# A change to a kernel

A Trainium2 kernel in raw Bass. Each change is traced through the code before it is run; then its result is given, and at the end why.

## The inputs

From the reference program:

~~~python
D_MODEL = 1024
BATCH = 1
SEQ = 256
DEPTH = 1
N_MEM = 256
NORM_EPS = 1e-6
NEG_INF = -1e30
RWKV_HEADS = 8
RWKV_HEAD_DIM = 64
RWKV_WIDTH = RWKV_HEADS * RWKV_HEAD_DIM
DECAY_LORA = 64
ICLR_LORA = 64
GATE_LORA = 128
RWKV_COLS = 3 * RWKV_WIDTH + DECAY_LORA + ICLR_LORA + GATE_LORA
RWKV_SPLITS = [RWKV_WIDTH, 2 * RWKV_WIDTH, 3 * RWKV_WIDTH, 3 * RWKV_WIDTH + DECAY_LORA, 3 * RWKV_WIDTH + DECAY_LORA + ICLR_LORA]
LN_X_EPS = 64e-5
KK_EPS = 1e-12
MOBA_HEADS = 8
MOBA_HEAD_DIM = 64
MOBA_WIDTH = MOBA_HEADS * MOBA_HEAD_DIM
MOBA_BLOCK = 256
MOBA_TOP_BLOCKS = 3
Q_CHUNK = 64
REL_BUCKETS = 32
REL_MAX_DISTANCE = 4096
N_BRANCHES = 2
IN_COLS = RWKV_COLS + 3 * MOBA_WIDTH + N_BRANCHES * D_MODEL
XATTN_HEADS = 4
XATTN_HEAD_DIM = 128
XATTN_WIDTH = XATTN_HEADS * XATTN_HEAD_DIM
N_GROUPS = 4
EXPERTS_PER_GROUP = 8
N_EXPERTS = N_GROUPS * EXPERTS_PER_GROUP
TOP_K_EXPERTS = 2
D_EXPERT = 512
MOE_BLOCK = 128
DEPTH_2 = 2
N_RET_HEADS = 4
RET_HEAD_DIM = 128
CHUNK = 128
def setup_inputs(seed=0):
    out = dict(first_inputs(seed))
    for name, value in second_inputs(seed + 1).items():
        if name != "x":
            out[name + "_2"] = value
    return out
def setup_inputs(seed=0):
    import zlib
    import numpy as np
    out = dict(_drawn_inputs(seed))
    spreads = {}
    factors = {'mem_norm': 3.395,
     'k_k': 2.808,
     'ln_x_w': 2.684,
     'norm_xattn': 3.407,
     'ret_norm_g_2': 2.804,
     'conv_b_pw1_2': 8.0,
     'conv_b_dw_2': 6.048,
     'conv_ln_b_2': 25.699,
     'conv_b_pw2_2': 7.709,
     'norm_ffn': 2.99,
     'pool_scale_2': 2.913,
     'conv_ln_g_2': 2.824}
    for name, (base, spread) in spreads.items():
        noise = np.random.default_rng([zlib.crc32(name.encode()), seed]).standard_normal(out[name].shape)
        drawn = base * np.exp(spread * noise) if base else spread * noise
        out[name] = jnp.asarray(drawn.astype(out[name].dtype))
    for name, factor in factors.items():
        out[name] = (out[name] * factor).astype(out[name].dtype)
    return out
~~~

## The kernel

This version passes the check below. Parts that the changes do not touch are left out, as marked.

~~~python
import math
from contextlib import ExitStack
import numpy as np
import concourse.bass as bass
from concourse import mybir
F32 = mybir.dt.float32
F32R = mybir.dt.float32r
I32 = mybir.dt.int32
U32 = mybir.dt.uint32
ALU = mybir.AluOpType
ACT = mybir.ActivationFunctionType
AX_X = mybir.AxisListType.X
P = 128
D = 1024
T = 256
KT = D // P
NORM_EPS = 1e-6
N_PAIR = 4
HD = 64
N_CHUNK = T // HD
RW_TILES = 14
LN_X_EPS = 64e-5
KK_EPS = 1e-12
DECAY_C = math.exp(-0.5)
LEVELS = 6
A_HEADS = 8
A_SCALE = 64 ** -0.5
NEG = -1e30
REL_BUCKETS = 32
REL_MAX = 4096
X_HEADS = 4
X_SCALE = 128 ** -0.5
N_EXP = 32
QUAD = 4
N_QUAD = N_EXP // QUAD
SLOTS = P // QUAD
# ... lines 37 to 42 stand in the diff
POOL_PAD = 16
TAPS = 31
DIAG_PARTS = [slice(i, min(i + 8, TAPS)) for i in range(0, TAPS, 8)]
V_TILES = 5
D_FF = 2816
FF_CHUNK = 256
FF_STEPS = D_FF // FF_CHUNK
EPS2 = 1e-6
ROUND = 1.5 * 2.0 ** 23
TWO_PI_PARTS = (6.28125, 0.00193500518798828125, 2 * math.pi - 6.28125 - 0.00193500518798828125)
PI_BELOW = 3.1415925
SLAB = 2048
RING = 12
RING_A = 4
REGION = 1024
CF = {}
_n = 0
for _name, _w in (("ident", P), ("blk", P), ("tri", P), ("m_strict", HD), ("m_incl", HD), ("reset", T),
                  ("iota", P), ("group", N_EXP), ("invfreq", HD), ("rcount", 4 * POOL_PAD),
                  ("onehot", 384), ("flip", P)):
    CF[_name] = (_n, _w)
    _n += _w
CF_COLS = _n
VECTORS = (("mem_norm", 8), ("norm_mix", 8), ("norm_xattn", 8), ("norm_ffn", 8), ("tshift_mu", 14),
           ("decay_w0", 4), ("iclr_a0", 4), ("k_k", 4), ("k_a", 4), ("r_k", 4), ("ln_x_w", 4), ("ln_x_b", 4),
           ("mixer_norm_g_2", 16), ("ffn_norm_g_2", 16), ("ret_norm_g_2", 4), ("pool_scale_2", 4),
           ("conv_b_pw1_2", 16), ("conv_b_dw_2", 8), ("conv_ln_g_2", 8), ("conv_ln_b_2", 8))
COL = {}
# ... lines 71 to 75 left out
_n += KT * TAPS
# ... lines 77 to 94 left out
    return sum(engine in s[2] for s in STEPS[:STEP_NO[name] + 1])
# ... lines 96 to 105 left out
def shape_constants():
# ... lines 107 to 121 left out
    put("group", np.tile(np.arange(N_EXP) // 8 * 1.0, (P, 1)))
    put("invfreq", np.tile(np.float32(10000.0) ** (-np.arange(HD, dtype=np.float32) / np.float32(HD)), (P, 1)))
    t1 = np.arange(1, POOL_PAD + 1, dtype=np.float32)
# ... lines 125 to 138 left out
def build(nc, a, out):
    ctx = ExitStack()
    with ctx:
        def sb(name, shape, dt=F32):
            return ctx.enter_context(nc.sbuf_tensor(name, shape, dt))
        def sem(name):
            return ctx.enter_context(nc.semaphore(name))
        with ExitStack() as first_name:
            arena, xn, hT = (first_name.enter_context(nc.sbuf_tensor(name, shape, F32)) for name, shape in (
                ("arena", [P, 40 * REGION]),
                ("xn", [P, 2 * D]),
                ("hT", [P, KT, T])))
        pairs_r = [sb(f"pair_r{i}", [P, 2 * REGION], F32R) for i in range(20)]
# ... lines 152 to 163 left out
        def region(i, n=1):
            return arena[:, i * REGION:(i + n) * REGION]
# ... lines 166 to 178 left out
        uT = arena[:, 8 * REGION:8 * REGION + RW_TILES * (T + 1)].rearrange("p (j t) -> p j t", j=RW_TILES)
        mixT = arena[:, 12 * REGION:12 * REGION + RW_TILES * T].rearrange("p (j t) -> p j t", j=RW_TILES)
# ... lines 181 to 250 left out
        rq, rk = rows2(30), rows2(31)
        q2T, k2T = wide(32), wide(33)
        scT = region(34, 2)[:, 0:RET_HEADS * 384].rearrange("p (h c) -> p h c", h=RET_HEADS)
        ang, angn, sin2, cos2 = (memT[:].rearrange("p k t -> p (k t)")[:, 1280 + P * i:1280 + P * (i + 1)]
                                 .rearrange("p (a f) -> p a f", a=2) for i in range(4))
        oT2, dO, sqO = region(30), region(31), region(24)
        upool = memT[:].rearrange("p k t -> p (k t)")[:, 0:4 * (T + POOL_PAD)].rearrange("p (g t) -> p g t", g=4)
        xn_flat = xn.rearrange("p a n -> p (a n)")
        pool_a = xn_flat[:, 0:4 * (T + POOL_PAD)].rearrange("p (g t) -> p g t", g=4)
        pool_b = xn_flat[:, 4 * (T + POOL_PAD):7 * (T + POOL_PAD)].rearrange("p (g t) -> p g t", g=3)
        pool_y = wide(28)
        catT = region(32, 2).rearrange("p (k t) -> p k t", k=KT)
        def region_r(i, n=1):
            o = i % 2 * REGION
            return pairs_r[i // 2][:, o:o + n * REGION]
        ff_s = region(24).rearrange("p (b n) -> p b n", b=2)
        ff_hi, ff_lo = (region_r(i).rearrange("p (b n) -> p b n", b=2) for i in (25, 28))
        slab_hi = [[region_r(i, 2) for i in order] for order in ((26, 30, 34, 32), (30, 34, 32, 26))]
        def slab_lo(slot):
            return region_r(2 * slot, 2)
        def by_tile(i):
            return region(i, 2).rearrange("p (k t) -> p k t", k=KT)
        uconv = region(24, 3)[:, 0:KT * (T + TAPS - 1)].rearrange("p (k t) -> p k t", k=KT)
        gconv, conv, dconv, sqconv = by_tile(27), by_tile(30), by_tile(32), by_tile(34)
        rconv = memT[:, 0, :]
        diag = region(32, 4)[:, 0:TAPS * P].rearrange("p (j c) -> p j c", j=TAPS)
        s_const = sem("s_const")
        s_cols = sem("s_cols")
# ... lines 279 to 285 stand in the diff
        s_act = sem("s_act")
        s_relin = sem("s_relin")
        s_ssq = sem("s_ssq")
        s_rms = sem("s_rms")
        s_xn = sem("s_xn")
        s_hTp = sem("s_hTp")
        s_hTa = sem("s_hTa")
        s_hTv = sem("s_hTv")
        s_unit = sem("s_unit")
        s_uev = sem("s_uev")
        s_step = sem("s_step")
        s_stepA = sem("s_stepA")
        s_stepV = sem("s_stepV")
        s_mix = sem("s_mix")
        s_lora = sem("s_lora")
        s_sq = sem("s_sq")
        s_cum = sem("s_cum")
        s_exp = sem("s_exp")
        s_rkr = sem("s_rkr")
        s_own = sem("s_own")
        s_ops = sem("s_ops")
        s_sqY = sem("s_sqY")
        s_x = sem("s_x")
        s_rel = sem("s_rel")
        s_relv = sem("s_relv")
        s_reld = sem("s_reld")
        s_rell = sem("s_rell")
        s_toep = sem("s_toep")
# ... lines 314 to 337 left out
        s_flag = sem("s_flag")
# ... lines 339 to 344 left out
        s_grp = sem("s_grp")
# ... lines 346 to 370 left out
        s_pad = sem("s_pad")
# ... lines 372 to 400 left out
        s_glu = sem("s_glu")
# ... lines 402 to 412 left out
        s_fin = sem("s_fin")
        s_out = sem("s_out")
        s_sp = sem("s_sp")
        def kmajor(w, k0, nk, c0, nc_):
            return w.rearrange("(k p) n -> p k n", p=P)[:, k0:k0 + nk, c0:c0 + nc_]
        static_a = []
        def chunk(w, c0, width=512):
            return [(kmajor(w, 4 * h, 4, c0, width), 4, width) for h in range(2)]
        w_in = a["w_in"][0]
        for c0 in (0, 512, 1024):
            static_a += chunk(w_in, c0)
        static_a += chunk(w_in, 1536, 256)
        for c0 in range(1792, 5376, 512):
            static_a += chunk(w_in, c0)
        for c0 in (0, 512):
            static_a += chunk(a["w_kv_x"][0], c0)
        for h in range(2):
            static_a += [(kmajor(a[n][0], 0, 4, 512 * h, 512), 4, 512) for n in ("w_o_rwkv", "w_o_moba")]
        for c0 in (0, 512):
            static_a += chunk(a["w_out"][0], c0)
        static_a += chunk(a["w_q_x"][0], 0)
        for h in range(2):
            static_a.append((kmajor(a["w_o_x"][0], 0, 4, 512 * h, 512), 4, 512))
        NA = len(static_a)
        assert NA % RING_A == 2
        def slot_a(i):
            return (i + 2) % RING_A
        def use_a(i):
# ... lines 441 to 449 stand in the diff
        for c0 in (0, 512, 2048, 1024, 1536):
            static_b += chunk(ret_in, c0)
        for c0 in (0, 512):
            static_b += chunk(a["mix_w_out_2"][0], c0)
        def feed_forward_slabs(l):
            slabs = []
            for s in range(FF_STEPS):
                c0 = s * FF_CHUNK
                slabs += [(kmajor(a[n][l], 0, KT, c0, FF_CHUNK), KT, FF_CHUNK)
                          for n in ("ffn_w_gate_2", "ffn_w_up_2")]
                slabs.append((kmajor(a["ffn_w_down_2"][l], 2 * s, 2, 0, D), 2, D))
            return slabs
        ff_first = [N_MOE + len(static_b)]
        static_b += feed_forward_slabs(0)
        for c0 in (0, D, 512, D + 512):
            static_b += chunk(a["conv_w_pw1_2"][0], c0)
        for c0 in (0, 512):
            static_b += chunk(a["conv_w_pw2_2"][0], c0)
        ff_first.append(N_MOE + len(static_b))
        static_b += feed_forward_slabs(1)
        def ff_slab(l, s, i, q):
            j = ff_first[l] + 3 * s + i
            return slot_b(j), 16 * (q + use_b(j))
        def ff_order(s, i):
            if i == 2:
                return 3 * s + (4 if s < FF_STEPS - 1 else 2)
            return 3 * s - 1 + i if s else i
        def slot_of(i):
            return slot_a(i) if i < NA else slot_b(N_MOE + i - NA)
        def use_of(i):
            return use_a(i) if i < NA else use_b(N_MOE + i - NA)
        def turn_no(u):
            return u - (u > 4)
# ... lines 483 to 489 stand in the diff
        block = ctx.enter_context(nc.Block())
        freed = []
        @block.gpsimd
        def _(pool):
            pool.memset(uT[:, :, 0:1], 0.0).then_inc(s_zero, 1)
            for dst, value in ((eps_kk, KK_EPS), (eps_ln, LN_X_EPS), (eps_2, EPS2)):
                pool.memset(dst, value).then_inc(s_eps, 1)
            pool.memset(zeros[:], 0.0).then_inc(s_eps, 1)
            pool.memset(ones[:], 1.0).then_inc(s_eps, 1)
            pool.wait_ge(s_const, 16)
            for i, m in enumerate((Xm, XT)):
                for h in range(2):
                    pool.wait_ge(s_zero, 1 + 2 * i + h)
                    o = 64 * h
                    pool.tensor_copy(m[o:o + 64, :].rearrange("p (g s) -> p g s", s=HD),
                                     ident[o:o + 64, o:o + 64].unsqueeze(1).broadcast_to([64, 16, HD])
                                     ).then_inc(s_zero, 1)
            pool.wait_ge(s_relv, 2)
            pool.dma_start(rel_dram, rel_row).then_inc(s_reld, 16)
            pool.wait_ge(s_reld, 16)
            pool.wait_ge(s_step, filled("G"))
            with nc.allow_non_contiguous_dma(reason="overlapping rows"):
                pool.dma_start(toe_f, bass.AP(rel_dram.tensor, 0, [[1, P], [384, A_HEADS], [1, T]])
                               ).then_inc(s_rell, 16)
            pool.wait_ge(s_x, 8)
# ... lines 515 to 523 stand in the diff
            pool.memset(uconv[:, :, 0:TAPS - 1], 0.0).then_inc(s_pad, 1)
            def build_diagonals(i, taps):
                n = taps.stop - taps.start
                o = COL["w_dw"] + (V_TILES + i) * TAPS
                pool.tensor_tensor(diag[:, taps, :], ident.unsqueeze(1).broadcast_to([P, n, P]),
                                   colv[:, o + taps.start:o + taps.stop].unsqueeze(2).broadcast_to([P, n, P]), ALU.mult
# ... lines 530 to 538 stand in the diff
                    build_diagonals(i, taps)
        @block.scalar
        def _(act):
            n_act = [0]
            def own(ins):
                n_act[0] += 1
                ins.then_inc(s_act, 1)
                return n_act[0]
            def sum_squares(u, src, done=None, first=0):
                own(act.activation(small[:, 57:58], eps_2, ACT.Sqrt))
                for t in range(2):
                    if done is not None:
                        act.wait_ge(done, first + (t + 1) * (2 if done is s_x else 1))
                    act.activation(xn[:, t, :], src[:, t, :], ACT.Square,
                                   accum_out=small[:, 16 + t:17 + t]).then_inc(s_ssq, 1)
                    act.wait_ge(s_ssq, 2 * u + t + 1)
                    act.activation(small[:, 18 + t:19 + t], small[:, 16 + t:17 + t], ACT.Sqrt, scale=1.0 / D,
                                   bias=eps_2).then_inc(s_rms, 1)
            def gain_a(u, dst, gain):
                for k in (0, 1, 4, 5):
                    act.wait_ge(s_hTp, 4 * turn_no(u) + k // 2 + 1)
                    act.activation(dst[:, k, :], ps[:, 4 + k // 2, (k % 2) * T:(k % 2 + 1) * T], ACT.Copy,
                                   scale=col(*gain(k))).then_inc(s_hTa, 1)
            act.wait_ge(s_xin, 16)
            act.wait_ge(s_eps, 3)
            sum_squares(0, x)
            act.wait_ge(s_cols, 16)
            gain_a(0, hT, lambda k: ("norm_mix", k))
# ... lines 567 to 570 left out
            def unit(g, dst, func=ACT.Copy):
# ... lines 572 to 575 left out
                act.activation(dst, src, func).then_inc(s_uev, 1)
# ... lines 577 to 663 left out
            sum_squares(2, x, s_x, 4 - 4)
# ... lines 665 to 681 left out
            sum_squares(3, x, s_x, 8 - 4)
# ... lines 683 to 695 left out
            with act.Fori(0, N_QUAD) as q:
                act.wait_ge(s_selT, q + 1)
                act.activation(selT, ps[:, 2, 0:256], ACT.Copy).then_inc(s_selTc, 1)
                act.wait_ge(s_grp, 6 * q + 2)
# ... lines 700 to 702 left out
                act.wait_ge(s_grp, 6 * q + 6)
                act.activation(yq[:, 512:1024], ps[:, 0, :], ACT.Copy).then_inc(s_ya, 1)
            with overflow(act):
                act.wait_ge(s_comb, N_QUAD)
                with act.Fori(0, N_EXP) as e:
# ... lines 708 to 717 left out
            sum_squares(4, x, s_x, 12 - 4)
# ... lines 719 to 723 left out
            for i in range(2):
                unit(31 + i, upool[:, 2 * i:2 * i + 2, POOL_PAD:])
# ... lines 726 to 747 left out
            def round_slab(l, s, i, q=0):
                slot, landed = ff_slab(l, s, i, q)
                act.wait_ge(s_slab[slot], landed)
                act.activation(slab_hi[l][ff_order(s, i) % 4], arena[:, slot * SLAB:(slot + 1) * SLAB], ACT.Copy
# ... lines 752 to 756 left out
            def feed_forward(l):
# ... lines 758 to 771 left out
                with act.Fori(0, 2) as q:
# ... lines 773 to 778 left out
            sum_squares(6, x, s_x, x_done(2) - 4)
            gain_a(6, hT, lambda k: ("ffn_norm_g_2", k))
            feed_forward(0)
            sum_squares(7, x, s_x, x_done(3) - 4)
            gain_a(7, hT, lambda k: ("mixer_norm_g_2", KT + k))
            for g in range(8):
                part, gate, pair = g // 4, g // 2 % 2, g % 2
                act.wait_ge(s_unit, 37 + g + 1)
                for j in range(2):
                    k = 4 * part + 2 * pair + j
                    src = ps[:, (37 + g) % 3, j * T:(j + 1) * T]
                    if gate:
                        ins = act.activation(gconv[:, k, :], src, ACT.Sigmoid, bias=col("conv_b_pw1_2", KT + k))
                    else:
                        ins = act.activation(uconv[:, k, TAPS - 1:], src, ACT.Identity, bias=col("conv_b_pw1_2", k))
                ins.then_inc(s_uev, 1)
            for i in range(KT - V_TILES):
                act.wait_ge(s_dused, TAPS * (i + 1))
# ... lines 797 to 804 left out
            for k in range(KT):
                act.wait_ge(s_cn, k // 4 + 1)
                act.activation(gconv[:, k, :], gconv[:, k, :], ACT.Silu, scale=col("conv_ln_g_2", k),
# ... lines 808 to 810 left out
            sum_squares(8, x, s_x, x_done(4) - 4)
            gain_a(8, hT, lambda k: ("ffn_norm_g_2", KT + k))
            feed_forward(1)
            sum_squares(9, x, s_x, x_done(5) - 4)
        @block.vector
        def _(dve):
# ... lines 817 to 844 left out
            for g in range(7):
                dve.wait_ge(s_uev, g + 1)
# ... lines 847 to 993 left out
            def add_half(t, h, bank):
                part = x[:, t, h * 512:(h + 1) * 512]
                dve.tensor_tensor(part, part, ps[:, bank, :], ALU.add).then_inc(s_x, 1)
# ... lines 997 to 1043 left out
            for t in range(2):
                ins = dve.tensor_scalar(emask[:, t, :], const("group"), gidx[:, t, 0:1], None, ALU.is_equal)
# ... lines 1046 to 1080 left out
            dve.tensor_copy(flag[:], count_max).then_inc(s_flag, 1)
            with dve.Fori(0, N_QUAD) as q:
                def spread(v):
                    return v[:, :, bass.ds(q * QUAD, QUAD)].unsqueeze(3).broadcast_to([P, 2, QUAD, SLOTS])
                def slots(v):
                    return v.rearrange("p a (j s) -> p a j s", j=QUAD)
                iota = const("iota")[:, 0:SLOTS].unsqueeze(1).unsqueeze(1).broadcast_to([P, 2, QUAD, SLOTS])
                dve.tensor_tensor(slots(sel), spread(rank), iota, ALU.is_equal).then_inc(s_selv, 1)
                dve.wait_ge(s_selv, q + 1)
                dve.tensor_tensor(slots(selw), slots(sel), spread(weight), ALU.mult).then_inc(s_sel, 1)
# ... lines 1091 to 1096 left out
                dve.wait_ge(s_grp, 6 * q + 4)
                dve.wait_ge(s_silu, q + 1)
                dve.tensor_tensor(hid, hid_s, ps[:, 0, :], ALU.mult).then_inc(s_hid, 1)
                dve.wait_ge(s_grp, 6 * q + 5)
                dve.tensor_copy(yq[:, 0:512], ps[:, 3, :]).then_inc(s_yv, 1)
            dve.wait_ge(s_comb, N_QUAD)
            with overflow(dve):
                with dve.Fori(0, N_EXP) as e:
# ... lines 1105 to 1138 left out
            own(dve.memset(pool_a[:, :, 0:POOL_PAD], 0.0))
            own(dve.memset(pool_b[:, :, 0:POOL_PAD], 0.0))
            dve.wait_ge(s_trig, 1)
            for i, (src, dst) in enumerate(((q2, rq), (k2, rk))):
                dve.wait_ge(s_uev, 29 + 2 * i)
# ... lines 1144 to 1153 left out
            dve.wait_ge(s_uev, 33)
            dve.wait_ge(s_pad, 1)
            sums_of = [None] * 4
            src, first = upool, 0
            for i, w in enumerate(POOL_WINDOWS):
                dst, shift = (pool_a, pool_b)[i % 2], w // 2
                base = (0, 1)[i % 2]
                own(dve.tensor_tensor(dst[:, i - base:, POOL_PAD:], src[:, i - first:, POOL_PAD:],
                                      src[:, i - first:, POOL_PAD - shift:POOL_PAD + T - shift], ALU.add))
                sums_of[i] = dst[:, i - base, POOL_PAD:]
                src, first = dst, base
                n_first = const("rcount")[:, i * POOL_PAD:(i + 1) * POOL_PAD]
                now = upool[:, i, POOL_PAD:]
                own(dve.tensor_tensor(pool_y[:, i, 0:POOL_PAD], sums_of[i][:, 0:POOL_PAD], n_first, ALU.mult))
                dve.tensor_tensor(pool_y[:, i, 0:POOL_PAD], pool_y[:, i, 0:POOL_PAD], now[:, 0:POOL_PAD], ALU.subtract)
                ins = dve.scalar_tensor_tensor(pool_y[:, i, POOL_PAD:], sums_of[i][:, POOL_PAD:], 1.0 / w,
                                               now[:, POOL_PAD:], ALU.mult, ALU.subtract)
# ... lines 1171 to 1183 left out
            dve.wait_ge(s_uev, 37)
# ... lines 1185 to 1191 left out
            def split_slab(l, s, i, q=0):
                m = ff_order(s, i)
                slot = ff_slab(l, s, i, q)[0]
                dve.wait_ge(s_hi, 12 * q + (3 * FF_STEPS * l + m + 1))
                dve.tensor_tensor(slab_lo(slot), arena[:, slot * SLAB:(slot + 1) * SLAB],
# ... lines 1197 to 1209 left out
            def feed_forward(l, norm):
# ... lines 1211 to 1218 left out
                    dve.wait_ge(s_hh, 4 * q + n + 1)
                    dve.tensor_tensor(ff_lo[:, b, :], ff_s[:, b, :], ff_hi[:, b, :].bitcast(F32), ALU.subtract
                                      ).then_inc(s_fh, 1)
                    split_slab(l, s, 2, q)
                    if s < FF_STEPS - 2:
                        split_slab(l, s + 2, 0, q)
                        split_slab(l, s + 2, 1, q)
                split_slab(l, 1, 1)
                step(0)
                with dve.Fori(0, 2) as q:
                    for s in range(1, 5):
                        step(s, q)
                for s in range(9, FF_STEPS):
                    step(s)
                add_residual(3 + 2 * l, (4, 5, 6, 7), norm)
            split_first(0)
            add_residual(2, (4, 5, 2, 3), lambda t: normalise_tile(6, x, t))
            gain_v(6, hT, lambda k: ("ffn_norm_g_2", k))
            split_rows(0, 6)
            feed_forward(0, lambda t: normalise_tile(7, x, t))
            gain_v(7, hT, lambda k: ("mixer_norm_g_2", KT + k))
            dve.wait_ge(s_pad, 2)
            for part in range(2):
                if part == 0:
                    tiles = range(4)
                    dve.wait_ge(s_uev, 37 + 4)
                    own(dve.tensor_tensor(uconv[:, 0:4, TAPS - 1:], uconv[:, 0:4, TAPS - 1:], gconv[:, 0:4, :],
# ... lines 1246 to 1252 stand in the diff
                def add_taps(tap, j, n):
                    dve.wait_ge(s_tap, n - accs + TAPS * part)
                    for k in tiles:
                        o = COL["w_dw"] + k * TAPS
                        ins = dve.scalar_tensor_tensor(acc(j, k), uconv[:, k, bass.ds(tap, T)],
                                                       colv[:, bass.ds(tap + o, 1)], acc(j, k), ALU.mult, ALU.add)
                    ins.then_inc(s_tap, 1)
                for k in tiles:
                    ins = dve.tensor_scalar(conv[:, k, :], uconv[:, k, 0:T], col("w_dw", k * TAPS),
                                            col("conv_b_dw_2", k), ALU.mult, ALU.add)
                ins.then_inc(s_tap, 1)
                for j in range(1, accs):
                    for k in tiles:
                        ins = dve.tensor_scalar(acc(j, k), uconv[:, k, j:j + T], col("w_dw", k * TAPS + j), None,
                                                ALU.mult)
                    ins.then_inc(s_tap, 1)
                rest = accs + (TAPS - accs) // accs * accs
                with dve.Fori(accs, rest, accs) as tap:
                    for j in range(accs):
                        add_taps(tap + j, j, tap + (j + 1))
                for tap in range(rest, TAPS):
                    add_taps(tap, tap - rest, tap + 1)
                dve.wait_ge(s_tap, TAPS * (part + 1))
                for j in range(1, accs):
                    for k in tiles:
                        ins = dve.tensor_tensor(conv[:, k, :], conv[:, k, :], acc(j, k), ALU.add)
                    own(ins)
                dve.nop().then_inc(s_cv, 1)
# ... lines 1281 to 1287 left out
            for h in range(2):
                half = slice(4 * h, 4 * h + 4)
                dve.tensor_tensor(gconv[:, half, :], dconv[:, half, :], rconv.unsqueeze(1).broadcast_to([P, 4, T]),
# ... lines 1291 to 1297 left out
        def _(pe):
# ... lines 1299 to 1320 left out
            def take(n, width=512):
                views = []
                for i in range(at[0], at[0] + n):
                    pe.wait_ge(s_slab[slot_of(i)], 16 * use_of(i))
                    views.append(slab(slot_of(i), 4, width))
# ... lines 1326 to 1329 left out
            def bank_of_unit():
                g = g_no[0]
                g_no[0] += 1
                if g >= 3:
                    pe.wait_ge(s_uev, g - 2)
                return g % 3
            def proj_T(views, act_T, tiles, free):
                b = bank_of_unit()
                for i, n in enumerate(tiles):
# ... lines 1339 to 1432 left out
            def within_chunk(name, lhs, rhs):
                b = begin(name)
                for first in range(2):
                    for i in range(8):
                        for par in range(2):
                            h, cp, c = par ^ first, i // 4, i % 4
# ... lines 1439 to 1521 left out
            pe.wait_ge(s_uev, 25)
# ... lines 1523 to 1614 left out
            pe.wait_ge(s_uev, 27)
# ... lines 1616 to 1626 left out
                ins.then_inc(s_xpt, 1)
            for h in range(X_HEADS):
                pe.wait_ge(s_xptc, h + 1)
                for m in range(2):
                    ins = pe.matmul(ps[:, (7, 0)[h // 2], (h % 2) * T:(h % 2 + 1) * T], vx[:, m, h * P:(h + 1) * P],
                                    xprobsT[:, h, m * T:(m + 1) * T], start=(m == 0), stop=(m == 1))
                if h % 2:
                    ins.then_inc(s_xo, 1)
            pe.wait_ge(s_xoc, 2)
            residual(oxT, range(4), halves_a(1), (4, 1, 2, 3))
            assert at[0] == NA and len(freed) == NA
            turn(3)
            pe.wait_ge(s_hTa, 16)
            pe.wait_ge(s_hTv, 16)
            for t in range(2):
                for k in range(KT):
                    ins = pe.matmul(ps[:, 0, t * HD:t * HD + 36], hT[:, k, t * P:(t + 1) * P], w_router[:, k, :],
                                    start=(k == 0), stop=(k == KT - 1))
            ins.then_inc(s_route, 1)
            pe.wait_ge(s_eps, 5)
            for i in range(4):
                pe.matmul(ps[:, 4 + i, :], zeros[:, 0:P], zeros[:], start=True, stop=True)
            pe.wait_ge(s_rv, 3)
            pe.matmul(ps[:, 1, 0:32], tri, chosen[:, 0, :], start=True, stop=True, skip_group_check=True)
            pe.matmul(ps[:, 1, 32:64], tri, chosen[:, 1, :], start=True, stop=False, skip_group_check=True)
            pe.matmul(ps[:, 1, 32:64], ones[:], chosen[:, 0, :], start=False, stop=True, skip_group_check=True)
            for t in range(2):
                ins = pe.matmul(ps[:, 1, 64:96], ones[:], chosen[:, t, :], start=(t == 0), stop=(t == 1),
# ... lines 1655 to 1671 stand in the diff
                ins.then_inc(s_selT, 1)
                for k in range(KT):
                    for t in range(2):
                        ins = pe.matmul(ps[:, k // 4, (k % 4) * P:(k % 4 + 1) * P], xn[:, t, k * P:(k + 1) * P],
                                        sel[:, t, :], start=(t == 0), stop=(t == 1))
                    if k % 4 == 3:
                        ins.then_inc(s_gat, 1)
                pe.wait_ge(s_xg, 2 * q + 2)
                experts(lambda k: xgT[:, k, :], 0, q, 3, True, False)
                experts(lambda k: xgT[:, 4 + k, :], 1, q, 3, False, True)
                experts(lambda k: xgT[:, k, :], 2, q, 0, True, False)
                experts(lambda k: xgT[:, 4 + k, :], 3, q, 0, False, True)
                pe.wait_ge(s_hid, q + 1)
                for k in range(4):
                    ins = pe.transpose(ps[:, 1, k * P:(k + 1) * P], hid[:, k * P:(k + 1) * P], ident)
                ins.then_inc(s_hidT, 1)
                pe.wait_ge(s_hidTc, q + 1)
                experts(lambda k: hidT[:, k, :], 4, q, 3, True, True)
                experts(lambda k: hidT[:, k, :], 5, q, 0, True, True)
                pe.wait_ge(s_selTc, q + 1)
                pe.wait_ge(s_yv, q + 1)
                pe.wait_ge(s_ya, q + 1)
                for i in range(4):
                    ins = pe.matmul(ps[:, 4 + i, :], selT[:, (i // 2) * P:(i // 2 + 1) * P],
# ... lines 1696 to 1701 stand in the diff
                    for b in range(O_BLOCKS):
                        n = O_BLOCKS * e + b
                        pe.wait_ge(s_osel, n + 1)
                        for t in range(2):
                            ins = pe.transpose(ps[:, 2, t * P:(t + 1) * P], selw[:, t, :], ident)
                        ins.then_inc(s_oselT, 1)
                        for k in range(KT):
                            for t in range(2):
                                ins = pe.matmul(ps[:, k // 4, (k % 4) * P:(k % 4 + 1) * P],
                                                xn[:, t, k * P:(k + 1) * P], sel[:, t, :],
                                                start=(t == 0), stop=(t == 1))
                            if k % 4 == 3:
                                ins.then_inc(s_ogat, 1)
                        pe.wait_ge(s_oxg, 2 * O_BLOCKS * e + 2 * b + 2)
                        pe.wait_ge(s_oslab, 96 * e + 96)
                        for bank in (3, 0):
                            for k in range(KT):
                                ins = pe.matmul(ps[:, bank, :], xgT[:, k, :],
                                                slab((2 if bank == 0 else 0) + k // 4)[:, k % 4, :],
                                                start=(k == 0), stop=(k == KT - 1))
                            ins.then_inc(s_omm, 1)
                        pe.wait_ge(s_ohid, n + 1)
                        for k in range(4):
                            ins = pe.transpose(ps[:, 1, k * P:(k + 1) * P], hid[:, k * P:(k + 1) * P], ident)
                        ins.then_inc(s_ohidT, 1)
                        pe.wait_ge(s_ohidTc, n + 1)
                        for i, bank in enumerate((3, 0)):
                            for k in range(4):
                                ins = pe.matmul(ps[:, bank, :], hidT[:, k, :], slab(4 + i)[:, k, :],
# ... lines 1731 to 1740 left out
                        if b == O_BLOCKS - 1:
                            pe.nop().then_inc(s_ofree, 1)
# ... lines 1743 to 1747 left out
            def two_units(proj, first, second):
                v = take(2)
                proj(v, hT, first, False)
# ... lines 1751 to 1782 left out
            pe.wait_ge(s_uev, 35)
# ... lines 1784 to 1796 left out
            pe.wait_ge(s_uev, 37)
            residual(catT, (4, 5, 6, 7, 0, 1, 2, 3), halves_a(2), (4, 5, 2, 3),
                     ready=lambda k: pe.wait_ge(s_cat, k + 1) if k < 4 else pe.wait_ge(s_catp, 4))
            def feed_forward(l):
                def halves(s, i, q, tiles, width):
                    m = ff_order(s, i)
                    pe.wait_ge(s_split, 12 * q + (3 * FF_STEPS * l + m + 1))
                    hi = slab_hi[l][m % 4].rearrange("p (k n) -> p k n", k=tiles)
                    return hi, slab_lo(ff_slab(l, s, i, q)[0]).rearrange("p (k n) -> p k n", k=tiles)
# ... lines 1806 to 1830 left out
                        if last:
                            ins.then_inc(s_res, 1)
                    if not last:
                        ins.then_inc(s_fd, 1)
                def both(s, q):
                    gate_up(s + 1, q)
                    down(s, q)
                for i in range(4):
                    pe.matmul(ps[:, 4 + i, :], zeros[:, 0:P], zeros[:], start=True, stop=True)
                gate_up(0, 0)
                with pe.Fori(0, 2) as q:
                    for s in range(4):
                        both(s, q)
                for s in range(8, FF_STEPS - 1):
                    both(s, 0)
                down(FF_STEPS - 1, 0, last=True)
                n_res[0] += 4
                for s in range(FF_STEPS):
                    freed.extend([(s_gu, 2 * FF_STEPS * l + 2 * s + 1 + i) for i in range(2)])
                    freed.append((s_fd, (FF_STEPS - 1) * l + s + 1) if s < FF_STEPS - 1 else (s_res, n_res[0]))
                at[0] += 3 * FF_STEPS
            turn(6)
            norm_done(6)
            feed_forward(0)
            pe.wait_ge(s_x, x_done(3))
            turn(7)
            norm_done(7)
            for _ in range(4):
# ... lines 1859 to 1866 stand in the diff
                    pe.matmul(ps[:, bass.ds(i + 4, 1), 0:T], diag[:, tap, :], uconv[:, bass.ds(i + V_TILES, 1), tap:tap + T],
                              start=(tap == 0), stop=(tap == TAPS - 1)).then_inc(s_dused, 1)
            for k in range(KT):
                if k in (0, 4):
                    pe.wait_ge(s_cv, k // 4 + 1)
                if k >= V_TILES:
                    pe.wait_ge(s_cpe, k - V_TILES + 1)
                ins = pe.matmul(ps[:, 3, 0:T], ones[:], conv[:, k, :], start=(k == 0), stop=(k == KT - 1))
            ins.then_inc(s_cm, 1)
            for k in range(KT):
                if k % 4 == 0:
                    pe.wait_ge(s_csq, k // 4 + 1)
                ins = pe.matmul(ps[:, 7, 0:T], ones[:], sqconv[:, k, :], start=(k == 0), stop=(k == KT - 1))
            ins.then_inc(s_cvar, 1)
            pe.wait_ge(s_bp, 16)
            residual(gconv, range(KT), halves_a(2), (4, 5, 0, 1), b_pw2, lambda k: pe.wait_ge(s_cz, k + 1))
            turn(8)
            norm_done(8)
            feed_forward(1)
            assert at[0] == len(freed) == NA + len(static_b)
        @block.sync
        def _(sp):
            sp.dma_start(cf[:], a["const_f"]).then_inc(s_const, 16)
            sp.dma_start(x[:], a["x"][0].rearrange("(a p) d -> p a d", p=P)).then_inc(s_xin, 16)
            sp.dma_start(colv[:, 0:N_VECTORS], a["vectors"]).then_inc(s_cols, 16)
            sp.dma_start(rel[:], a["rel_bias"]).then_inc(s_relin, 16)
            sp.dma_start(mem, a["mem"][0].rearrange("(a p) d -> p a d", p=P)).then_inc(s_memin, 16)
            small_weights = [(pos_i[:], a["pos_columns"]), (lora_up[0:64, :], a["decay_up"][0]), (lora_up[64:128, :], a["iclr_up"][0]),
                             (gate_up, a["gate_up"][0]), (ci[:], a["const_i"])]
            small_weights += [(w_router[:, :, lo:hi], a[name][0].rearrange("(k p) n -> p k n", p=P))
                              for name, lo, hi in (("w_router_group", 0, 4), ("w_router_expert", 4, 36))]
            assert len(small_weights) == N_SMALL_LOADS
            for i, (src, tiles, width) in enumerate(static_a):
                if i == RING_A:
                    for dst, small_src in small_weights:
                        sp.dma_start(dst, small_src).then_inc(s_rows, 16)
                if i >= RING_A:
                    sp.wait_ge(*freed[i - RING_A])
                sp.dma_start(slab(slot_a(i), tiles, width), src).then_inc(s_slab[slot_a(i)], 16)
            def load_group(first, group):
                for j in range(QUAD):
                    e = first + j
                    kind, part = group // 2, group % 2
                    if kind < 2:
                        w = a[("w_exp_gate", "w_exp_up")[kind]][0].rearrange("e (k p) n -> p e k n", p=P)
                        src = w[:, bass.ds(e, 1), 4 * part:4 * part + 4, :]
                    else:
                        w = a["w_exp_down"][0].rearrange("e (k p) n -> p e k n", p=P)
                        src = w[:, bass.ds(e, 1), :, 512 * part:512 * part + 512]
                    g = group * QUAD + j
                    sp.dma_start(slab(slot_b(g)).unsqueeze(1), src).then_inc(s_slab[slot_b(g)], 16)
            sp.wait_ge(s_oa, 1)
            for group in range(3):
# ... lines 1920 to 1935 stand in the diff
                    for kind, name in enumerate(("w_exp_gate", "w_exp_up", "w_exp_down")):
                        w = a[name][0].rearrange("e (k p) n -> p e k n", p=P)[:, bass.ds(e, 1)]
                        for half in range(2):
                            part = w[:, :, 4 * half:4 * half + 4, :] if kind < 2 else w[:, :, :, 512 * half:512 * half + 512]
                            sp.dma_start(slab(2 * kind + half).unsqueeze(1), part).then_inc(s_oslab, 16)
                sp.wait_ge(s_ocomb, O_BLOCKS * N_EXP)
            for i, (src, tiles, width) in enumerate(static_b):
                if i < RING:
                    sp.wait_ge(s_grp, (N_MOE + i - RING) // QUAD + 1)
                else:
                    sp.wait_ge(*freed[NA + i - RING])
                slot = slot_b(N_MOE + i)
                sp.dma_start(slab(slot, tiles, width), src).then_inc(s_slab[slot], 16)
            for t in range(2):
                sp.wait_ge(s_fin, t + 1)
                sp.dma_start(out[0, t * P:(t + 1) * P, :], xn[:, t, :]).then_inc(s_out, 16)
            sp.wait_ge(s_out, 32)
N_SMALL_LOADS = 7
_VIEWS = ("x", "mem", "rel_bias", "w_in", "decay_up", "iclr_up", "gate_up", "w_o_rwkv", "w_o_moba", "w_out", "w_q_x",
          "w_kv_x", "w_o_x", "w_router_group", "w_router_expert", "w_exp_gate", "w_exp_up", "w_exp_down",
          "norm_final", "final_norm_g_2", "ret_w_in_2", "pool_w_2", "mix_w_out_2", "conv_w_pw1_2", "conv_w_pw2_2",
          "conv_b_pw2_2", "ffn_w_gate_2", "ffn_w_up_2", "ffn_w_down_2")
def columns(inputs):
    rows = [np.asarray(inputs[name]).reshape(m, P).T for name, m in VECTORS]
    taps = np.asarray(inputs["conv_w_dw_2"]).reshape(TAPS, KT, P).transpose(2, 1, 0).reshape(P, KT * TAPS)
    return np.ascontiguousarray(np.concatenate(rows + [taps], axis=1))
def kernel(**inputs):
    from concourse import bacc
# ... lines 1964 to 1967 left out
    arrays.update(const_f=const_f, const_i=const_i, const_d=const_d, vectors=columns(inputs),
                  pos_columns=np.ascontiguousarray(np.asarray(inputs["positions_2"]).reshape(2, P).T))
# ... lines 1970 to 1975 left out
~~~

## The check

Each version is built for the chip and then run in the instruction-level simulator with its race detector on. The run must end, and the outputs must be finite and agree with the reference within bounds. A version can fail by a data race, a semaphore race, a deadlock, NaN or inf, wrong values, a read of memory that it has not written, or a refusal by the build. The simulator fills memory that was never written with NaN and refuses most reads of bytes that still belong to an earlier tile. The race detector takes semaphore waits and drains, with what follows from them, as order. Queue order serves between TensorE's matmuls and transposes, except in the row-tile case below; on another engine it does not order a compute instruction's write after an earlier compute instruction's read, whatever the distance. It also counts as data races, when nothing orders them, two engines on one PSUM bank and 32-partition quadrant, reads included; two matmuls from different row tiles of one tiling mode into one bank and quadrant; and two Pool instructions in which different Q7 cores both read or both write the same 16 partitions, the cores being counted from each operand's start partition. A wait on an engine's compute instruction covers its earlier compute instructions. Most reads of SBUF or PSUM bytes last written under another tensor's name are refused, padding included.

## Change 1, to the kernel above

~~~diff
--- before.py
+++ after.py
@@ -37,6 +37,7 @@
 D_EXP = 512
 O_BLOCKS = -(-(T - SLOTS) // P)
 BIG = 3e38
+NOP_AT = (10,)
 RET_HEADS = 4
 RET_SCALE = 128 ** -0.5
 POOL_WINDOWS = (2, 4, 8, 16)
@@ -279,7 +280,7 @@
         s_rows = sem("s_rows")
         s_xin = sem("s_xin")
         s_memin = sem("s_memin")
-        s_slab = [sem(f"s_slab{i}") for i in range(RING)]
+        s_slab = [sem(f"s_slab{i}") for i in range(RING + QUAD)]
         s_zero = sem("s_zero")
         s_eps = sem("s_eps")
         s_vec = sem("s_vec")
@@ -441,9 +442,13 @@
             return len([1 for j in range(i + 1) if slot_a(j) == slot_a(i)])
         base_use = [len([1 for j in range(NA) if slot_a(j) == s]) for s in range(RING)]
         def slot_b(j):
-            return (RING_A + j) % RING
+            if j < RING:
+                return (RING_A + j) % RING
+            return j if j < RING + QUAD else (RING_A + j - QUAD) % RING
         def use_b(j):
-            return base_use[slot_b(j)] + j // RING + 1
+            if RING <= j < RING + QUAD:
+                return 1
+            return base_use[slot_b(j)] + (j if j < RING else j - QUAD) // RING + 1
         N_MOE = 6 * N_EXP
         static_b = []
         ret_in = a["ret_w_in_2"][0]
@@ -483,7 +488,8 @@
         def x_done(n):
             return 4 * (n + 1) + (4 if n >= 2 else 0)
         def slab(slot, tiles=4, width=512):
-            return arena[:, slot * SLAB:slot * SLAB + tiles * width].rearrange("p (k n) -> p k n", k=tiles)
+            o = slot * SLAB if slot < RING else 30 * REGION + (slot - RING) * SLAB
+            return arena[:, o:o + tiles * width].rearrange("p (k n) -> p k n", k=tiles)
         def overflow(engine):
             engine.wait_ge(s_flag, 1)
             return engine.If(engine.value_load(flag[0:1, 0:1], min_val=0, max_val=T) > SLOTS)
@@ -515,9 +521,10 @@
             for dst, name in ((row_mid, "norm_final"), (row_out, "final_norm_g_2")):
                 with nc.allow_non_contiguous_dma(reason="one row to all partitions"):
                     pool.dma_start(dst, bass.AP(a[name].tensor, 0, [[0, P], [1, D]])).then_inc(s_gains, 16)
+            pool.memset(upool[:, :, 0:POOL_PAD], 0.0).then_inc(s_pad, 1)
+            pool.wait_ge(s_grp, 4)
             pool.dma_start(decay, a["const_d"]).then_inc(s_gains, 16)
             pool.dma_start(pool_w, a["pool_w_2"][0].rearrange("g c d -> c g d")).then_inc(s_gains, 16)
-            pool.memset(upool[:, :, 0:POOL_PAD], 0.0).then_inc(s_pad, 1)
             pool.wait_ge(s_x, 12)
             pool.dma_start(b_pw2, a["conv_b_pw2_2"]).then_inc(s_bp, 16)
             pool.wait_ge(s_x, x_done(3))
@@ -530,9 +537,10 @@
                                    ).then_inc(s_diag, 1)
             for taps in DIAG_PARTS:
                 build_diagonals(0, taps)
-            pool.wait_ge(s_uev, 37 + 8)
-            pool.tensor_tensor(uconv[:, 4:KT, TAPS - 1:], uconv[:, 4:KT, TAPS - 1:], gconv[:, 4:KT, :], ALU.mult
-                               ).then_inc(s_glu, 1)
+            for k in (5, 6, 7, 4):
+                pool.wait_ge(s_uev, 37 + (7 if k == 5 else 8))
+                pool.tensor_tensor(uconv[:, k, TAPS - 1:], uconv[:, k, TAPS - 1:], gconv[:, k, :], ALU.mult
+                                   ).then_inc(s_glu, 1)
             for i in range(1, KT - V_TILES):
                 for taps in DIAG_PARTS:
                     pool.wait_ge(s_dused, TAPS * (i - 1) + taps.stop)
@@ -1246,7 +1254,7 @@
                                           ALU.mult))
                 else:
                     tiles = range(4, V_TILES)
-                    dve.wait_ge(s_glu, 1)
+                    dve.wait_ge(s_glu, 4)
                 accs = 2 if part == 0 else 4
                 def acc(j, k):
                     return conv[:, k, :] if j == 0 else wide(36)[:, (j - 1) + (k - tiles[0]), :]
@@ -1655,17 +1663,19 @@
                                 skip_group_check=True)
             ins.then_inc(s_route, 1)
             def experts(lhs, group, q, bank, first, last):
+                peeled = isinstance(q, int)
+                slots = [slot_b((0 if peeled else 6 * QUAD) + group * QUAD + j) for j in range(QUAD)]
                 for j in range(QUAD):
                     g = group * QUAD + j
-                    pe.wait_ge(s_slab[slot_b(g)], 16 * (2 * q + use_b(g)))
+                    uses = use_b(g) if peeled else 2 * q + (use_b(6 * QUAD + g) - 2)
+                    pe.wait_ge(s_slab[slots[j]], 16 * uses)
                 for k in range(4):
                     for j in range(QUAD):
                         ins = pe.matmul(ps[32 * j:32 * j + 32, bank, :], lhs(k)[:, 32 * j:32 * j + 32],
-                                        slab(slot_b(group * QUAD + j))[:, k, :], start=(first and k == 0),
+                                        slab(slots[j])[:, k, :], start=(first and k == 0),
                                         stop=(last and k == 3), skip_group_check=True)
                 ins.then_inc(s_grp, 1)
-            pe.wait_ge(s_flag, 1)
-            with pe.Fori(0, N_QUAD) as q:
+            def quad(q):
                 pe.wait_ge(s_sel, q + 1)
                 for t in range(2):
                     ins = pe.transpose(ps[:, 2, t * P:(t + 1) * P], selw[:, t, :], ident)
@@ -1696,6 +1706,10 @@
                                     yq[:, (i % 2) * 512:(i % 2 + 1) * 512], start=False, stop=True,
                                     skip_group_check=True)
                 ins.then_inc(s_comb, 1)
+            pe.wait_ge(s_flag, 1)
+            quad(0)
+            with pe.Fori(1, N_QUAD) as q:
+                quad(q)
             with overflow(pe):
                 pe.nop().then_inc(s_ofree, 1)
                 with pe.Fori(0, N_EXP) as e:
@@ -1859,8 +1873,8 @@
                 v = take(2)
                 proj_T(v, hT, (0, 1), False)
                 proj_T(v, hT, (2, 3), True)
-            pe.wait_ge(s_glu, 1)
             with pe.Fori(0, KT - V_TILES) as i:
+                pe.wait_ge(s_glu, i + 1)
                 for tap in range(TAPS):
                     if any(tap == taps.start for taps in DIAG_PARTS):
                         pe.wait_ge(s_diag, len(DIAG_PARTS) * i + (tap // 8 + 1))
@@ -1920,16 +1934,21 @@
                 if group == 2:
                     sp.wait_ge(*freed[NA - 1])
                 load_group(0, group)
-            with sp.Fori(0, N_QUAD - 1) as q:
+            sp.wait_ge(s_x, 8)
+            load_group(0, 3)
+            for group in range(4, 7):
+                sp.wait_ge(s_grp, group - 3)
+                load_group(group // 6 * QUAD, group % 6)
+            with sp.Fori(0, N_QUAD - 2) as q:
                 first = q * QUAD
-                for group in range(3, 9):
+                for group in range(7, 13):
                     sp.wait_ge(s_grp, 6 * q + group - 2)
-                    if group == 4:
+                    if group in NOP_AT:
                         sp.nop().then_inc(s_sp, 1)
                     load_group(first + group // 6 * QUAD, group % 6)
-            for group in range(3, 6):
-                sp.wait_ge(s_grp, 6 * (N_QUAD - 1) + group - 2)
-                load_group((N_QUAD - 1) * QUAD, group)
+            for group in range(6 * N_QUAD - 5, 6 * N_QUAD):
+                sp.wait_ge(s_grp, group - 2)
+                load_group(group // 6 * QUAD, group % 6)
             with overflow(sp):
                 with sp.Fori(0, N_EXP) as e:
                     sp.wait_ge(s_ofree, e + 1)
~~~

### Trace

1. Hunks in order.
- `NOP_AT = (10,)` is new.
- `s_slab` grows from 12 to 16 semaphores.
- `slot_b` and `use_b` send j = 12..15 to slots 12..15, and shift j ≥ 16 back by QUAD.
- `slab` maps slots 12..15 to arena regions 30..37.
- Pool: the `upool` pad memset moves up, and the `decay` and `pool_w` loads now wait for `s_grp` 4.
- Pool: the GLU product is split by k in the order 5, 6, 7, 4, with four `s_glu` increments.
- DVE waits for `s_glu` 4.
- PE `experts` picks its slots by `peeled`. The body becomes `quad(q)`, run once as `quad(0)` and then in `Fori(1, N_QUAD)`.
- PE waits for `s_glu` i + 1 inside the convolution loop.
- SP: group 3 of quad 0 is loaded early after `s_x` 8, groups 4..6 are peeled, the loop covers 7..12 with 6 trips, and the tail covers 43..47.

2. GLU split. ACT group g = 4 writes `uconv` k = 4, 5, and g = 6 writes `gconv` k = 4, 5; g = 5 and 7 do the same for k = 6, 7. For k = 5 Pool waits `s_uev` 37+7, which covers g = 6. The others wait for 37+8. PE trip i reads k = 5 + i: trip 0 waits `s_glu` 1 (k = 5), trip 1 waits 2 (k = 6), trip 2 waits 3 (k = 7). DVE reads k = 4 and waits 4. Each consumer waits for the increment of its own tile, so this closes.

3. New arena range. Slot 12 starts at 30·1024 and slot 15 ends at 38·1024, inside the 40 regions. Does a Pool load collide with it? `decay` and `pool_w` now wait for `s_grp` 4, which PE raises after group 3 of quad 0 has read slots 12..15. That covers the first use. Their exact addresses, and those of the MoE scratch tiles, are in left-out lines, so nothing more is drawn from them.

4. Intended slot schedule, with G = 6·quad + group. From `slot_b(4G)`: G=0 → (4+0)%12 = 4..7. G=1 → 8..11. G=2 → (4+8)%12 = 0..3. G=3 → 12..15. For j ≥ 16, (4 + j − 4)%12 = j%12: G=4 → 4..7, G=5 → 8..11, G=6 → 0..3, G=7 → 4..7. With these slots the waits are right: G=4 after `s_grp` 1 (G=0 done), G=5 after 2, G=6 after 3 (G=2 done), and from G=7 `6 * q + group - 2` = 5 (G=4 done). The last loop trip, q=5, covers 37..42, and the tail 43..47 ends at 47. The indices of experts are right too: group 7 gives `first + 4`, part 1.

5. PE side. In quad 0 `peeled` holds and the slots are as above. In the loop the slots are `slot_b(24 + g)` = g%12, so group 0 reads 0..3, group 1 reads 4..7, group 2 reads 8..11 and group 3 reads 0..3. That agrees with step 4 for G = 6..9.

6. SP side: does the loader use the same slots? `load_group` is printed and no hunk touches it. It says `g = group * QUAD + j` and `slab(slot_b(g))`, with `group` being the value passed, now `group % 6`. In the old code the period of 24 was a multiple of 12 and `slot_b` was one modulus, so the folded index was harmless. Now `slot_b` is not periodic.
- `load_group(4, 0)` for G=6 has g = 0..3, so it writes `slot_b(0..3)` = slots 4..7 rather than 0..3.
- G=7 (group 1) writes 8..11, while PE will read 4..7.
- G=8 (group 2) writes 0..3, while PE reads 8..11.
- G=9 (group 3) writes 12..15, while PE reads 0..3.
No line in `load_group` adds 6·QUAD.

7. Consequence in quad 0. The G=4 load into slots 4..7 is issued after `s_grp` 1. The G=6 load, also into slots 4..7, is issued after `s_grp` 3. `s_grp` 3 says that PE finished groups 0, 1, 2, whose slab waits are for the first use of slots 4..7, 8..11 and 0..3. Nobody has waited for the second landing in slot 4, and SP has no `s_slab` wait. Are the two DMAs ordered by the queue? The Trainium skill's page on DMA engines says that placing two DMAs on one queue or engine does not order them, and that only the completion semaphore does. The two writes of the same bytes are therefore unordered.

8. The reader is exposed as well. PE reads slot 4 for G=4 only after group 3, the hidden product, the transpose and `s_hidTc` 1. That read ends with `s_grp` 5. The G=6 overwrite needs only `s_grp` 3, so nothing stops it from landing before or during that read. Both the write against write and the write against read stand on every schedule.

9. Semaphore on the same slot. For G=4 PE waits `s_slab[4]` at 16·`use_b(16)` = 16·(base + 12//12 + 1) = 16·(base+2). Increments for both G=4 and G=6 can be in flight at once, so G=6 can help to meet that wait. This is a semaphore race from the same fault.

10. Further on, counts for slot 0. In quad 1, group 3 has `use_b(36)` = base + 32//12 + 1 = base+3, plus 2·1 − 2, so it wants 16·(base+3). Slots 0..3 are filled only by group 2 of each quad: base+1 at G=2, base+2 at G=8. The third fill is G=14, issued after `s_grp` 12, while PE stands at `s_grp` 9. That is a hang if the run gets that far. It lies in quad 1, after the quad 0 overlap.

11. Peeled `quad(0)` arithmetic. `s_selT`, `s_comb` and `s_sel` counts still advance once per quad, and `q + 1` works for an int. The SP nop at group 10 only increments `s_sp`. Static slabs: `slot_b(192)` = 0, and the wait (192−12)//4 + 1 = 46 matches the intended map. These hold on their own.

12. Weighing. The earliest fault is the G=6 load into slots 4..7 over the unwaited G=4 load and ahead of its PE read, in quad 0 and on every schedule. The semaphore overlap on `s_slab[4]` accompanies it, and the hang in quad 1 comes later. The forecast is a data race, with the semaphore report and the hang as the alternatives.

Verdict before the run: it fails with a data race (chance of passing: 3 in 100).

### Result

The version failed with a data race.

~~~text
RaceCondition: Single-core race (core 0)
WRITE(arena) without proper synchronization with prior op WRITE(arena) that updates s_slab4 to 32, but this WRITE only waited on s_slab4 >= 16. Both are SDMA packets (numbered per (queue, engine) ring, over the whole run, in the order their producers registered them): prior is packets on HWDGE queue of SP (qSPDynamicHW) engines 0,1,2,3,4,5,6,7,8,9,10,11,12,13,14,15 (#66 on engine 0); current is packets on HWDGE queue of SP (qSPDynamicHW) engines 0,1,2,3,4,5,6,7,8,9,10,11,12,13,14,15 (#74 on engine 0): same ring (engine 0), but no packet from #66 up to (not including) #74 carries DMB or WB, and [cut]
Prior Instruction I-7397 :  SP DMACopy wait:S[s_grp]>=1 out=[dt.float32@arena_set+8192:[[40960, 128], [512, 4], [1, 512]]] in=[dt.float32@in_w_exp_down_set:[[1024, 128], [131072, 4], [1, 512]]] queue=qSPDynamicHW mode=Copy oob_is_err=True cce_op=AluOpType.bypass single_packet=False ant_dge_precooked=True  update:S[s_slab4]+=16
Current Instruction I-7407 :  SP DMACopy wait:S[s_grp]>=3 out=[dt.float32@arena_set+8192:[[40960, 128], [512, 4], [1, 512]]] in=[dt.float32@in_w_exp_gate_set+2097152:[[512, 128], [65536, 4], [1, 512]]] queue=qSPDynamicHW mode=Copy oob_is_err=True cce_op=AluOpType.bypass single_packet=False ant_dge_precooked=True  update:S[s_slab4]+=16
~~~

## Trying a fix

Steps 6 and 7 found this: I-7397 (`s_grp` 1, `s_slab4` to 32) is G=4, I-7407 (`s_grp` 3) is G=6, both at arena 8192, slot 4. The message's end is cut. `load_group` must receive the unreduced group and fold it only for expert, kind and part.

~~~diff
--- before.py
+++ after.py
@@ -1920,6 +1920,6 @@
             def load_group(first, group):
                 for j in range(QUAD):
-                    e = first + j
-                    kind, part = group // 2, group % 2
+                    e = first + group // 6 * QUAD + j
+                    kind, part = group % 6 // 2, group % 2
                     if kind < 2:
                         w = a[("w_exp_gate", "w_exp_up")[kind]][0].rearrange("e (k p) n -> p e k n", p=P)
@@ -1939,5 +1939,5 @@
             for group in range(4, 7):
                 sp.wait_ge(s_grp, group - 3)
-                load_group(group // 6 * QUAD, group % 6)
+                load_group(0, group)
             with sp.Fori(0, N_QUAD - 2) as q:
                 first = q * QUAD
@@ -1946,8 +1946,8 @@
                     if group in NOP_AT:
                         sp.nop().then_inc(s_sp, 1)
-                    load_group(first + group // 6 * QUAD, group % 6)
+                    load_group(first, group)
             for group in range(6 * N_QUAD - 5, 6 * N_QUAD):
                 sp.wait_ge(s_grp, group - 2)
-                load_group(group // 6 * QUAD, group % 6)
+                load_group(0, group)
             with overflow(sp):
                 with sp.Fori(0, N_EXP) as e:
~~~

G=6 now goes to slots 0..3, free at `s_grp` 3. From G=7 each load reuses the slots of G−3 and waits for `s_grp` G−2. A loop trip advances 24 slabs, two turns of the 12-slot ring, so static slots serve, and the tail's 43..47 agree with `use_b`. Expert indices are unchanged. The remaining risk is scratch in regions 30..37, whose addresses are left out; a pass is likely. Chance of passing: 87 in 100.

The patched version passed the check.

The pass confirms that unfolded groups give loader and `experts` the same slots, in the simulator; the patched version was not run on a chip. The patch cures the fault: it moves the loads to other slots, adds no wait and keeps the early load of group 3 and the peeled `quad(0)`. The forecast's doubt about regions 30..37 rested on left-out lines; the run met no fault there. No printed place is left to mend.

## Why change 1 failed

The deciding rule is in the message and on the Trainium skill's DMA page: a shared queue or ring does not order two DMAs' writes; a wait on the first one's completion semaphore does. Before the change, folding was harmless, since 6·QUAD = 24 is a multiple of 12. A chip would be harmed too. By the code, the load can also overwrite slot 4 before PE's group 4 read, and later groups read slots into which the loader has put other groups' weights (not run).

The trace in hindsight. Step 6 decided it, by comparing `slab(slot_b(g))` in `load_group` with PE's slots; step 7 named the slot and the two waits that the message shows, and holds.

Recounted: base is 0 for slot 4, so the wait of step 9 is for 32. Slot 0 would fill at groups 2, 8 and 14, while PE wants base+3 at group 9, as step 10 has it.

The result settles step 7. The read overlap of step 8, the semaphore overlap of step 9 and the hang of step 10 were not run to. The patched version has none of them: groups 2, 6 and 9 are the first three to fill slot 0. Step 3 left the addresses of `decay` and `pool_w` open, since those lines are left out.

To carry over. When a change breaks the periodicity of a slot map, check every caller that passes a folded index, the unchanged loader included, and compare loader and reader slots for the first group past the fold.
